# A change to a kernel

A Trainium2 kernel in Tile. Each change is traced through the code before it is run; then its result is given, and at the end why.

## The inputs

From the reference program:

~~~python
D_MODEL = 1024
BATCH = 1
SEQ = 256
DEPTH = 2
HEAD_DIM = 64
A_HEADS = 8
B_HEADS = 4
C_HEADS = 4
A_WIDTH = A_HEADS * HEAD_DIM
B_WIDTH = B_HEADS * HEAD_DIM
C_WIDTH = C_HEADS * HEAD_DIM
MIX_WIDTH = A_WIDTH + B_WIDTH + C_WIDTH
MOBA_BLOCK = 256
MOBA_TOPK = 3
MOBA_QCHUNK = 128
RET_CHUNK = 256
MLSTM_CHUNK = 128
PAD_MULT = 256
CONV_K = 4
RMS_EPS = 1e-6
HEAD_NORM_EPS = 1e-5
ROPE_BASE = 10000.0
SPLIT_SIZES = [A_WIDTH] * 4 + [B_WIDTH] * 4 + [C_WIDTH] * 5 + [C_HEADS, C_HEADS]
N_IN = sum(SPLIT_SIZES)
DEPTH_2 = 1
GRID_W = 64
D_MIX = D_MODEL
N_Q_HEADS = 8
N_KV_HEADS = 2
GQA_GROUP = N_Q_HEADS // N_KV_HEADS
ATTN_W = N_Q_HEADS * HEAD_DIM
KV_W = N_KV_HEADS * HEAD_DIM
LRU_W = D_MIX - ATTN_W
LRU_BLOCKS = 8
LRU_BW = LRU_W // LRU_BLOCKS
LRU_C = 8.0
CONV_W = 4
CONV_PAD_L = 2
ROPE_THETA = 10000.0
ROPE_HALF = HEAD_DIM // 2
Q_BLOCK = 128
N_EXPERTS = 32
TOP_K = 4
D_FF = D_MODEL
SWIGLU_ALPHA = 1.702
SWIGLU_LIMIT = 7.0
MOE_BLOCK = 256
NORM_EPS = 1e-5
def setup_inputs(seed=0):
    out = dict(first_inputs(seed))
    for name, value in second_inputs(seed + 1).items():
        if name != "x":
            out[name + "_2"] = value
    return out
def setup_inputs(seed=0):
    import zlib
    import numpy as np
    out = dict(_drawn_inputs(seed))
    spreads = {}
    factors = {'b_gate_2': 8.0, 'b_up_2': 24.172, 'b_down_2': 8.0}
    for name, (base, spread) in spreads.items():
        noise = np.random.default_rng([zlib.crc32(name.encode()), seed]).standard_normal(out[name].shape)
        drawn = base * np.exp(spread * noise) if base else spread * noise
        out[name] = __import__('jax').numpy.asarray(drawn.astype(out[name].dtype))
    for name, factor in factors.items():
        out[name] = (out[name] * factor).astype(out[name].dtype)
    return out
~~~

## The kernel

This version passes the check below. Parts that the changes do not touch are left out, as marked.

~~~python
from collections import deque
from contextlib import ExitStack
import numpy as np
import concourse.bass as bass
import concourse.tile as tile
from concourse import mybir
F32 = mybir.dt.float32
F32R = mybir.dt.float32r
I32 = mybir.dt.int32
AF = mybir.ActivationFunctionType
OP = mybir.AluOpType
AX = mybir.AxisListType
NEG = -1e30
CAP = 64
LOOK = 3
def _cols(v):
    return np.asarray(v).reshape(-1, 128).T
def _col_layout():
    at, off = {}, 0
# ... lines 20 to 22 left out
    ):
        at[name] = (off, n)
        off += n
    return at, off
# ... lines 27 to 31 left out
def _constants():
# ... lines 33 to 35 left out
    def add(name, a):
        a = np.asarray(a, f).reshape(128, -1)
        CST[name] = (sum(b.shape[1] for b in parts), a.shape[1])
        parts.append(a)
    add("ident", np.eye(128))
# ... lines 41 to 54 left out
    th = (f(1) / (f(10000.0) ** np.linspace(0, 1, 32, dtype=f))).astype(f)
    ang = pos[:, :, None] * th
# ... lines 57 to 60 left out
    add("ccos", np.concatenate([np.cos(a) for a in rc for _ in range(2)], axis=2))
# ... lines 62 to 64 left out
    add("owner", np.where(p[:, None] // 32 == p[None, :] // 32, p[:, None] % 32, -1))
    return np.ascontiguousarray(np.concatenate(parts, axis=1), dtype=f)
# ... lines 67 to 69 left out
SEC2 = [("q", 0, 512), ("kv", 512, 256), ("lx", 768, 512), ("lg", 1280, 512)]
SPLIT2 = "AV VV AV VG AV AG AG AG VG AG VG VV AG AG VG VG VG VG VV AV AG AG VV VV".split()
def _prep(i):
    a = {k: np.asarray(v) for k, v in i.items()}
    z = {}
    def tiles(w, c, n):
        return np.ascontiguousarray(w[:, c:c + n].reshape(2, 4, 128, n).transpose(0, 2, 1, 3).reshape(2, 128, 4 * n))
    for l in range(2):
        for name, c, n in SEC1:
            z[f"w{l}_{name}"] = tiles(a["w_in"][l], c, n)
        for h in range(2):
            z[f"w{l}_o{h}"] = tiles(a["w_out"][l], 512 * h, 512)
    w2 = a["w_in_2"][0]
    heads = np.concatenate([np.arange(64) + 64 * h for h in (0, 4, 1, 5, 2, 6, 3, 7)])
    for name, c, n in SEC2:
        z[f"w2_{name}"] = tiles(w2[:, heads] if name == "q" else w2, c, n)
    for h in range(2):
        z[f"w2_o{h}"] = tiles(a["w_out_2"][0], 512 * h, 512)
    for name in ("w_gate_2", "w_up_2", "w_down_2"):
        w = a[name][0].reshape(32, 4, 2, 128, 1024).transpose(0, 1, 3, 2, 4)
        z[name] = np.ascontiguousarray(w).reshape(32, 4, 128, 2048)
    z["w_router"] = a["w_router_2"][0].reshape(8, 128, 32).transpose(1, 0, 2).reshape(128, 256)
    bd = np.zeros((128, 2, 2, 4, 128), np.float32)
    for g, name in enumerate(("lru_wa_2", "lru_wi_2")):
        w = a[name][0]
        for h in range(2):
            bd[64 * h:64 * h + 64, :, g, :, 64 * h:64 * h + 64] = w[:, h::2].transpose(2, 0, 1, 3)
# ... lines 97 to 103 stand in the diff
        c[:, COLS[name][0] + off:COLS[name][0] + off + v.shape[1]] = v
    for l in range(2):
        put(f"norm{l}", a["norm_w"][l])
        put(f"y{l}", a["ret_norm_w"][l])
        put(f"y{l}", a["mlstm_norm_w"][l], 2)
        put(f"cw{l}", a["conv_w"][l])
        put(f"cb{l}", a["conv_b"][l])
    put("n1g", a["norm1_g_2"][0])
    put("final", a["final_norm_w"])
    put("cw2", a["conv_w_2"][0])
    put("cb2", a["conv_b_2"][0])
    put("ba", a["lru_ba_2"][0])
    put("bi", a["lru_bi_2"][0])
    put("lam", a["lru_lam_2"][0])
    put("og", a["attn_out_g_2"][0])
    put("og", a["lru_out_g_2"][0], 4)
    put("n2g", a["norm2_g_2"][0])
    put("slotp", np.arange(128) % 64)
    z["cols"] = c
    z["rows"] = np.concatenate([a["final_norm_w"], a["final_g_2"], a["gate_bias"][0], a["gate_bias"][1],
                                a["q_norm_g_2"][0], a["k_norm_g_2"][0], a["b_router_2"][0]])[None, :]
    z["x"] = np.ascontiguousarray(a["x"].reshape(2, 128, 1024).transpose(1, 0, 2))
    z["const"] = CONST
    return {k: np.ascontiguousarray(v) for k, v in z.items()}
class _Chains:
    def __init__(self):
        self.now, self.chains = 0, []
    def add(self, *steps, after=None):
        if after is not None and after in self.chains:
            after[0].extend(steps)
# ... lines 134 to 154 left out
def _build(tc, T, out):
    nc = tc.nc
    V, S, G, PE = nc.vector, nc.scalar, nc.gpsimd, nc.tensor
    ctx = ExitStack()
    keep = ctx.enter_context(tc.tile_pool(name="keep", bufs=1))
    small = ctx.enter_context(tc.tile_pool(name="small", bufs=2))
    big = ctx.enter_context(tc.tile_pool(name="big", bufs=1))
# ... lines 162 to 164 left out
    def sections(prefix, secs, pairs):
        for n, _, c in secs:
            for h in range(2):
                seq.extend([(len(order), 0), (len(order), 1)])
                order.append((f"{prefix}_{n}", h, c))
        at = {}
        for p in pairs:
            h = p // 4
            for c in range(2):
                if (c, h) not in at:
                    at[c, h] = len(order)
                    order.append((f"{prefix}_o{c}", h, 512))
                seq.append((at[c, h], p % 4 // 2))
# ... lines 178 to 185 left out
    def give(*slots):
        free.extend(slots)
        while free and nxt[0] < len(order):
# ... lines 189 to 192 left out
            for o in range(0, 4, m):
                nc.sync.dma_start(t[:, o * n:(o + m) * n], T[name][ix][:, o * n:(o + m) * n])
            loaded[nxt[0]] = (t, i)
            nxt[0] += 1
    def release(i):
        give(loaded.pop(i)[1])
# ... lines 199 to 201 left out
    nc.scalar.dma_start(cst[:, :128], T["const"][:, CST["ident"][0]:CST["ident"][0] + 128])
    for hf in range(2):
        nc.sync.dma_start(x[:, hf, :], T["x"][:, hf, :])
    nc.scalar.dma_start(cols, T["cols"])
    ident, before, slots, owner = (cst[:, o:o + 128] for o in range(0, 512, 128))
    give(0, 1, 2, 3)
    one = keep.tile([128, 256], F32, name="one")
    V.memset(one, 1.0)
    rbc = keep.tile([128, 256], F32, name="rbc")
    def col(name, j, n=1):
        return cols[:, COLS[name][0] + j:COLS[name][0] + j + n]
    def load_const(d, name):
        o, n = CST[name]
        nc.sync.dma_start(d, T["const"][:, o:o + n])
    def load_row(d, name, q=None):
        o, n = ROWS[name]
        (q or nc.scalar).dma_start(d, T["rows"][0:1, o:o + n].to_broadcast([128, n]))
    def sm(name, *shape, dt=F32, bufs=None):
        return small.tile([128, *shape], dt, name=name, bufs=bufs or 2)
    def rsqrt(y, v, n, room=None):
        i, t = room or (sm("rs_i", 20, dt=I32)[:, :n], sm("rs_t", 20)[:, :n])
        V.tensor_scalar(i, v.bitcast(I32), 1, None, op0=OP.arith_shift_right)
        V.tensor_scalar(y.bitcast(I32), i, -1.0, float(0x5F3759DF), op0=OP.mult, op1=OP.add)
        for _ in range(3):
# ... lines 226 to 228 left out
    def rstd(y, ss, n, width, eps):
        v = sm("ms", 20)[:, :n]
        V.tensor_scalar(v, ss, 1.0 / width, eps, op0=OP.mult, op1=OP.add)
# ... lines 232 to 234 left out
        V.tensor_scalar(s, y, 2.0, None, op0=OP.add)
        V.reciprocal(s, s)
        V.tensor_tensor(s, s, y, op=OP.mult)
        V.tensor_tensor(s2, s, s, op=OP.mult)
# ... lines 239 to 241 left out
        V.scalar_tensor_tensor(p, p, 1.0, s, op0=OP.add, op1=OP.mult)
        V.tensor_scalar(p, p, 2.0, None, op0=OP.mult)
        return p
    def sum_sq(ss, src, junk, on_act):
        if on_act:
            S.activation(junk, src, AF.Square, accum_out=ss)
        else:
            V.tensor_tensor_reduce(junk, src, src, 1.0, 0.0, OP.mult, OP.add, ss)
    p1 = ExitStack()
    ps = p1.enter_context(tc.tile_pool(name="ps", bufs=1, space=bass.MemoryType.PSUM))
    mid = p1.enter_context(tc.tile_pool(name="mid", bufs=2))
    def bank(tag, bufs=1):
        return ps.tile([128, 512], F32, name=tag, bufs=bufs)
    npj = [0]
    def pj(s=None):
        npj[0] += 1
        return bank("pj" + (s or "ab"[(npj[0] - 1) // 2 % 2]), 2)
    def sc():
        return bank("sc", 2)
# ... lines 261 to 266 left out
    def split_chunk():
# ... lines 268 to 276 left out
        if eh == "A":
            S.activation(h, w, AF.Copy)
        else:
            V.tensor_copy(h, w)
        (V if el == "V" else G).tensor_tensor(lo, w, h.bitcast(F32), op=OP.subtract)
        chunks.append((h, lo))
        done[i] = done.get(i, 0) + 1
        if done[i] == 2:
            release(i)
# ... lines 286 to 290 left out
    def mm3(d, ah, al, bh, bl, start, stop):
        PE.matmul(d, ah, bh, start=start, stop=False, skip_group_check=True)
        PE.matmul(d, ah, bl, start=False, stop=False, skip_group_check=True)
        PE.matmul(d, al, bh, start=False, stop=stop, skip_group_check=True)
    def sec_tok(a, n=512, s=None):
        t = [pj(s), pj(s)]
        for c in range(4):
            h, lo = next_chunk()
            for k in range(2):
                kt = 2 * c + k
                for hf in range(2):
                    q = slice(128 * hf, 128 * hf + 128)
# ... lines 303 to 305 left out
    def sec_feat(a, s=None):
        t = [pj(s), pj(s)]
        for c in range(4):
            h, lo = next_chunk()
            for k in range(2):
                kt = 2 * c + k
                for fb in range(4):
                    f = slice(128 * fb, 128 * fb + 128)
# ... lines 314 to 317 left out
    def split_T(t, dst, kt, g):
        S.activation(dst[0][:, kt, :], t, AF.Copy, scale=g)
        V.scalar_tensor_tensor(dst[1][:, kt, :], t, g, dst[0][:, kt, :].bitcast(F32), op0=OP.mult, op1=OP.subtract)
    def to_T(src, dst, kt, gain):
        t = two(bank("tr"))
        for i in range(2):
            for hf in range(2):
                PE.transpose(t[:, i, 128 * hf:128 * hf + 128], src(kt + i, hf), ident)
# ... lines 326 to 329 left out
    last = [None]
    def x_T(hf, t=None):
        if t is None:
            t = [two(bank("tr")), two(bank("pv")), two(sc()), two(sc())]
        for kt in range(8):
            last[0] = PE.transpose(t[kt // 2][:, kt % 2, 128 * hf:128 * hf + 128], x[:, hf, 128 * kt:128 * kt + 128], ident)
        return t
    def x_stats(eps, junk, bc=True, on_act=False):
        ss, r, rh = sm("ss", 2), sm("rr", 2), sm("rh", 2)
        for hf in range(2):
            sum_sq(ss[:, hf:hf + 1], x[:, hf, :], junk[:, hf, :], hf or on_act)
        rstd(r, ss, 2, 1024, eps)
        V.tensor_scalar(rh, r, 0.5, None, op0=OP.mult)
# ... lines 343 to 345 left out
    def spread(r):
        def step():
            t = bank("tr")
            for hf in range(2):
                PE.matmul(t[:, 128 * hf:128 * hf + 128], r[:, hf:hf + 1].to_broadcast([128, 128]), ident, start=True, stop=True)
            S.activation(rbc, t[:, 0:256], AF.Copy)
        todo.add((3, step))
    def out_proj(yT, pairs):
        t = [[pj(), pj()] for _ in range(2)]
        for j, p in enumerate(pairs[:-1]):
            if j == 2:
                todo.flush()
            for c in range(2):
                h, lo = next_chunk()
                for k in range(2):
                    for hf in range(2):
                        q = slice(128 * hf, 128 * hf + 128)
# ... lines 363 to 366 left out
        for hf in range(2):
            q = slice(128 * hf, 128 * hf + 128)
# ... lines 369 to 372 left out
        for hf in range(2):
# ... lines 374 to 376 left out
    def silu2(dst, src):
        t = mid.tile([128, 512], F32, name="th")[:, :src.shape[-1]]
        S.activation(t, src, AF.Tanh, scale=0.5)
        V.scalar_tensor_tensor(dst, t, 1.0, src, op0=OP.add, op1=OP.mult)
    def gate2(dst, src, r):
        t = mid.tile([128, 512], F32, name="t2")[:, :src.shape[-1]]
        S.activation(t, src, AF.Copy, scale=r)
        silu2(dst, t)
    def head_norm(y, gate, dst):
        v, g = (u.rearrange("p a (h d) -> p (a h) d", d=64) for u in (y, gate))
        st = {}
        def centre():
# ... lines 389 to 391 left out
            V.tensor_tensor(v, v, s1[:, :, None].to_broadcast([128, 8, 64]), op=OP.subtract)
            st["sq"] = mid.tile([128, 512], F32, name="t2")
            S.activation(st["sq"], y.rearrange("p a b -> p (a b)"), AF.Square)
        def scale():
# ... lines 396 to 398 left out
            G.tensor_tensor(g, g, r[:, :, None].to_broadcast([128, 8, 64]), op=OP.mult)
        def gated():
            V.scalar_tensor_tensor(dst, y, 0.5, gate, op0=OP.mult, op1=OP.mult)
        return [(1, centre), (2, scale), (3, gated)]
# ... lines 403 to 405 left out
    gbs = sm("gb", 2, 8, bufs=1)
# ... lines 407 to 413 left out
    nc.sync.dma_start(s21[:, :1920], T["const"][:, o:o + 1920])
    nc.sync.dma_start(s22[:, :1152], T["const"][:, o + 1920:o + 3072])
    nc.sync.dma_start(cst[:, 128:], T["const"][:, CST["before"][0]:CST["before"][0] + 384])
# ... lines 417 to 419 left out
    def hybrid(l, xt):
        hT, yT = parts(8), parts(10)
        for kt in range(8):
            split_T(xt[kt // 2][:, kt % 2, :], hT, kt, col(f"norm{l}", kt))
# ... lines 424 to 430 left out
        rt, bT = two(t13[:, 0:1024]), four(t13[:, 1024:2048])
# ... lines 432 to 442 left out
        def scores_T(pp, kT, qT, factor, w, k0):
            c0, n = (256, 128) if k0 else (0, 256)
            t = [sc(), sc()]
            for i in range(2):
                for b in range(2):
                    p = slice(64 * b, 64 * b + 64)
# ... lines 449 to 464 left out
        def gates1():
# ... lines 466 to 468 left out
            S.activation(a, a, AF.Exp, scale=-1.0)
            p = log1p(a.rearrange("p a b -> p (a b)"), 8)
            V.tensor_scalar(m, f, 0.0, None, op0=OP.min)
            V.tensor_tensor(f, m, two(p), op=OP.subtract)
        def gates2():
            t = bank("tr")
            for k in range(2):
                for hf in range(2):
                    o = 256 * k + 128 * hf
                    PE.transpose(t[0:4, o:o + 128], st["gz"][:, hf, 4 * k:4 * k + 4], ident)
            g4 = mid.tile([4, 512], F32, name="t2")
            S.activation(g4, t[0:4, :], AF.Copy)
            m = mid.tile([4, 4, 256], F32, name="apr")
            st["sm"] = m
            V.tensor_tensor_scan(m[:, 0, :], one[0:4, :], g4[:, 256:512], 0.0, OP.mult, OP.add)
            V.tensor_tensor(m[:, 1, :], g4[:, 0:256], m[:, 0, :], op=OP.subtract)
            V.tensor_tensor_scan(m[:, 2, :], one[0:4, :], m[:, 1, :], 0.0, OP.mult, OP.max)
            V.tensor_tensor(m[:, 3, :], m[:, 0, :], m[:, 2, :], op=OP.add)
        def gates3():
            t = bank("tr")
            for k, s in ((0, 1), (1, 3)):
                for hf in range(2):
                    o = 8 * k + 4 * hf
                    PE.transpose(t[:, o:o + 4], st["sm"][:, s, 128 * hf:128 * hf + 128], ident[0:4, 0:4])
            st["uc"], st["fl"] = sm("uc", 8), sm("fl", 8)
            V.tensor_copy(st["uc"], t[:, 0:8])
            S.activation(st["fl"], t[:, 8:16], AF.Exp, scale=-1.0)
        def gates4(i):
            t = two(sc())
            uc = st["uc"]
            for j in range(2):
                h = 2 * i + j
                PE.matmul(t[:, j, :], ident[0:4, h:h + 1].to_broadcast([4, 128]), st["sm"][:, 2, :], start=True, stop=True)
            for j in range(2):
                h = 2 * i + j
                V.scalar_tensor_tensor(wx[:, h, 0:256], t[:, j, :], uc[:, h:h + 1], mask, op0=OP.subtract, op1=OP.add)
                V.scalar_tensor_tensor(wx[:, h, 256:384], t[:, j, 128:256], uc[:, 4 + h:5 + h], mask[:, 0:128],
                                       op0=OP.subtract, op1=OP.add)
            S.activation(wx[:, 2 * i:2 * i + 2, :], wx[:, 2 * i:2 * i + 2, :], AF.Exp, scale=-1.0)
        def c_mix(hf):
            t = bank("pv")[:, :260].rearrange("p (h d) -> p h d", d=65)
# ... lines 510 to 515 left out
            V.tensor_tensor(heads(hc[:, hf, :]), t[:, :, 0:64], q[:, :, None].to_broadcast([128, 4, 64]), op=OP.mult)
            G.tensor_tensor(hc[:, hf, :], hc[:, hf, :], co[:, hf, :], op=OP.mult)
        def b_T(j):
            t = two(bank("tr"))
            for i in range(2):
                for hf in range(2):
                    PE.transpose(t[:, i, 128 * hf:128 * hf + 128], rt[:, hf, 128 * (2 * j + i):128 * (2 * j + i) + 128], ident)
            S.activation(bT[:, 2 * j:2 * j + 2, :], t, AF.Copy)
        def b_mix():
            t = bank("pv")
# ... lines 526 to 530 left out
            S.activation(hb.rearrange("p a b -> p (a b)"), t, AF.Copy)
        def a_scores(hf, g):
# ... lines 533 to 536 left out
            for i in range(2):
                for b in range(2):
                    p = slice(64 * b, 64 * b + 64)
                    PE.matmul(t[b][:, 256 * i:256 * i + n], aq[p, 2 * g + i, 128 * hf:128 * hf + 128], ak[p, 2 * g + i, 0:n],
                              start=True, stop=True)
            mx, su = sm("amx", 4), sm("asum", 4, bufs=4)
# ... lines 543 to 551 left out
        def a_trans(hf, g, kb):
            t = bank("tr")
            for j in range(4):
                PE.transpose(t[:, 128 * j:128 * j + 128], st["pr", hf, g][:, j, 128 * kb:128 * kb + 128], ident)
# ... lines 556 to 558 left out
            else:
                S.activation(d, t, AF.Copy)
        def a_mix(hf):
            t = bank("pv")
# ... lines 563 to 569 left out
            G.tensor_tensor(g, g, q[:, :, None].to_broadcast([128, 8, 64]), op=OP.mult)
            V.scalar_tensor_tensor(y[:, hf, 0:512], t, 0.5, gA[:, hf, :], op0=OP.mult, op1=OP.mult)
        V.memset(cv[:, :, :, 64:65], 1.0)
        t = sec_tok(hT)
        for hf in range(2):
            S.activation(cv[:, hf, :, 0:64], heads(t[hf][:, 0:256]), AF.Copy, scale=r[:, hf:hf + 1])
            S.activation(co[:, hf, :], t[hf][:, 256:512], AF.Tanh, scale=rh[:, hf:hf + 1])
        G.tensor_scalar(co, co, 0.5, 0.5, op0=OP.mult, op1=OP.add)
        t = sec_feat(hT)
        rb = rbc[:, None, :].to_broadcast([128, 2, 256])
# ... lines 580 to 583 left out
        t = sec_tok(hT, 264)
        gz = sm("gz", 2, 8)
        st["gz"] = gz
        for hf in range(2):
# ... lines 588 to 593 left out
        t = sec_tok(hT)
        todo.finish(c_conv)
        for hf in range(2):
            s, o = heads(t[hf]), heads(rt[:, hf, :])
            cs = rcos[:, None, 64 * hf:64 * hf + 64].to_broadcast([128, 8, 64])
# ... lines 599 to 601 left out
            for a, b in ((0, 32), (32, 0)):
                V.scalar_tensor_tensor(heads(r1)[:, :, a:a + 32], s[:, :, b:b + 32], r[:, hf:hf + 1],
                                       sn[:, :, a:a + 32].to_broadcast([128, 8, 32]), op0=OP.mult, op1=OP.mult)
            G.tensor_tensor(rt[:, hf, :], rt[:, hf, :], r1, op=OP.add)
# ... lines 606 to 608 left out
        todo.add((2, c_last), after=c_sc)
        st["b_T"] = todo.add((3, lambda: b_T(0)), (1, lambda: b_T(1)))
        t = sec_tok(hT)
        for hf in range(2):
            S.activation(bv[:, hf, :], t[hf][:, 0:256], AF.Copy, scale=r[:, hf:hf + 1])
# ... lines 614 to 618 left out
        t = sec_feat(hT)
        for i in range(2):
            V.scalar_tensor_tensor(aq[:, 2 * i:2 * i + 2, :], t[i], 0.125, rb, op0=OP.mult, op1=OP.mult)
        t = sec_feat(hT)
# ... lines 623 to 628 left out
        t = sec_tok(hT)
        for hf in range(2):
            gate2(gA[:, hf, :], t[hf], r[:, hf:hf + 1])
        t = sec_tok(hT)
        todo.flush()
        for hf in range(2):
            S.activation(av[:, hf, :], t[hf], AF.Copy, scale=r[:, hf:hf + 1])
        todo.add((2, lambda: a_mix(0)), (1, lambda: a_mix(1)), (3, lambda: to_T(ysrc, yT, 0, None)), (1, lambda: to_T(ysrc, yT, 2, None)))
        out_proj(yT, PAIRS1)
    def mixer(xt):
        hT, yT = parts(8), parts(10)
        gain = sm("gain", 8, bufs=1)
        V.tensor_tensor(gain, col("n1g", 0, 8), col("final", 0, 8), op=OP.mult)
        for kt in range(8):
            split_T(xt[kt // 2][:, kt % 2, :], hT, kt, gain[:, kt:kt + 1])
# ... lines 644 to 647 left out
        t13, t14, t15, t16, t17, t18, t21, t22, t23 = (slot(i) for i in (13, 14, 15, 16, 17, 18, 21, 22, 23))
# ... lines 649 to 656 left out
        la = [four(t18[:, 1024:2048]), four(t22[:, 1024:2048])]
        li = [four(t22[:, 0:1024]), four(t23[:, 0:1024])]
        lt = [four(t23[:, 1024:2048]), four(t17[:, 0:1024])]
        lw = t21.rearrange("p (d g b f) -> p d g b f", d=2, g=2, b=4)
        nc.scalar.dma_start(t21, T["lru_w"])
        load_const(flat(cc), "ccos")
        load_const(flat(cs), "csin")
        lam, hb = sm("lam", 3, 8, bufs=1), sm("hb", 2, 8, bufs=1)
        l, m4 = col("lam", 0, 8), lam[:, 1, :]
        V.scalar_tensor_tensor(lam[:, 0, :], l, -1.0, l, op0=OP.mult, op1=OP.max)
        S.activation(lam[:, 0, :], lam[:, 0, :], AF.Exp, scale=-1.0)
        p = log1p(lam[:, 0, :], 8)
        V.tensor_scalar(m4, l, -1.0, 0.0, op0=OP.mult, op1=OP.max)
        V.tensor_tensor(m4, m4, p, op=OP.add)
        V.tensor_scalar(m4, m4, 4.0, None, op0=OP.mult)
# ... lines 672 to 674 left out
        for j, g in enumerate(("qg", "kg")):
            gr = t17[:, 1536 + 64 * j:1600 + 64 * j]
            load_row(gr, g)
            G.tensor_tensor(ct[:, j], cc, gr[:, None, :].to_broadcast([128, 2, 64]), op=OP.mult)
            for c in range(0, 64, 16):
                o = c + 16 if c % 32 == 0 else c - 16
                G.tensor_tensor(sn[:, j, :, c:c + 16], cs[:, :, c:c + 16], gr[:, None, o:o + 16].to_broadcast([128, 2, 16]),
                                op=OP.mult)
        st = {}
        def conv(b):
            w = lambda j: col("cw2", 4 * j + b)
            V.tensor_scalar(xc[:, b, :], cx[:, b, :], w(2), col("cb2", b), op0=OP.mult, op1=OP.add)
            for j, d, c in ((0, slice(2, 256), slice(0, 254)), (1, slice(1, 256), slice(0, 255)), (3, slice(0, 255), slice(1, 256))):
                V.scalar_tensor_tensor(xc[:, b, d], cx[:, b, c], w(j), xc[:, b, d], op0=OP.mult, op1=OP.add)
        def gate_pre(d, b):
# ... lines 690 to 693 left out
            a, i, tt = la[d][:, b, :], li[d][:, b, :], lt[d][:, b, :]
            S.activation(a, t[:, 0, :], AF.Tanh, scale=0.5, bias=hb[:, 0, j:j + 1])
            S.activation(i, t[:, 1, :], AF.Tanh, scale=0.5, bias=hb[:, 1, j:j + 1])
            S.activation(tt, a, AF.Tanh, scale=lam[:, 1, j:j + 1], bias=lam[:, 1, j:j + 1])
            S.activation(a, a, AF.Exp, scale=lam[:, 2, j:j + 1], bias=lam[:, 2, j:j + 1])
        def scan_in(d):
            a, i, tt, q = flat(la[d]), flat(li[d]), flat(lt[d]), flat(hs[d])
            V.scalar_tensor_tensor(i, i, 1.0, flat(xc), op0=OP.add, op1=OP.mult)
            G.tensor_tensor(q, a, a, op=OP.mult)
            V.scalar_tensor_tensor(tt, q, 1.0, tt, op0=OP.add, op1=OP.mult)
            S.activation(tt, tt, AF.Sqrt, scale=0.25)
            (V if d else G).tensor_tensor(i, i, tt, op=OP.mult)
        def scan(d):
            for b in range(4):
                o = slice(None, None, -1) if d else slice(None)
                V.tensor_tensor_scan(hs[d][:, b, o], la[d][:, b, o], li[d][:, b, o], 0.0, OP.mult, OP.add)
        qn = sm("qn", 2, 10, bufs=1)
        def rope():
            v, (s1, o) = qk.rearrange("p a (h d) -> p a h d", d=64), (two(u[:, 0:1280]) for u in (flat(y), t14))
            ss, sq = sm("qs", 2, 10, bufs=1), t14[:, 1280:1920]
            for hf in range(2):
                S.activation(sq, qk[:, hf, :], AF.Square)
                V.tensor_reduce(ss[:, hf, :], heads(sq), axis=AX.X, op=OP.add)
            for hf in range(2):
                for j, h0, n in ((0, 0, 8), (1, 8, 2)):
                    h = slice(h0, h0 + n)
                    V.tensor_tensor(heads(s1[:, hf, :])[:, h, :], v[:, hf, h, :], ct[:, j, hf, :][:, None, :].to_broadcast([128, n, 64]),
# ... lines 721 to 723 left out
                    for b in range(2):
                        V.tensor_tensor(o4[:, :, :, b, :], v4[:, :, :, 1 - b, :], s4[:, None, :, b, :].to_broadcast([128, n, 2, 16]),
                                        op=OP.mult)
                V.tensor_tensor(qk[:, hf, :], s1[:, hf, :], o[:, hf, :], op=OP.add)
            rstd(flat(qn), flat(ss), 20, 64, 1e-6)
            for hf in range(2):
                k = v[:, hf, 8:10, :]
                V.tensor_tensor(k, k, qn[:, hf, 8:10, None].to_broadcast([128, 2, 64]), op=OP.mult)
        def rope_T(blocks):
            t = bank("tr")
            for i, b in enumerate(blocks):
                for hf in range(2):
                    o = 256 * i + 128 * hf
                    PE.transpose(t[:, o:o + 128], qk[:, hf, 128 * b:128 * b + 128], ident)
            n = len(blocks)
            S.activation(aT[:, blocks[0]:blocks[0] + n, :], t[:, :256 * n].rearrange("p (a b) -> p a b", b=256), AF.Copy,
                         scale=0.125 if blocks[0] < 4 else 1.0)
        def scores(hf, g):
            pr = mid.tile([128, 4, 256], F32, name="apr")
            mx, su = sm("amx", 4), sm("asum", 4, bufs=4)
            st["pr", hf, g], st["sum", hf, g] = pr, su
            for b in range(2):
                t, p = sc(), slice(64 * b, 64 * b + 64)
# ... lines 747 to 751 left out
                for i in range(2):
                    j = 2 * i + b
                    S.activation(pr[:, j, :], t[:, 256 * i:256 * i + 256], AF.Exp, bias=mx[:, j:j + 1],
                                 scale=qn[:, hf, 4 * g + j:4 * g + j + 1], accum_out=su[:, j:j + 1])
        def trans(hf, g, kb):
            t = bank("tr")
            for j in range(4):
                PE.transpose(t[:, 128 * j:128 * j + 128], st["pr", hf, g][:, j, 128 * kb:128 * kb + 128], ident)
# ... lines 760 to 762 left out
            else:
                S.activation(d, t, AF.Copy)
        def mixed(hf):
            t = bank("pv")
# ... lines 767 to 775 left out
            for b in range(2):
                V.tensor_tensor(heads(y[:, hf, 256 * b:256 * b + 256]), heads(t[:, 256 * b:256 * b + 256]),
                                q[:, b::2][:, :, None].to_broadcast([128, 4, 64]), op=OP.mult)
        def out_norm(c):
            ss, q = sm("oss", 2), sm(f"orr{c}", 2, bufs=1)
            jk = t13 if c else flat(mid.tile([128, 4, 256], F32, name="apr"))
            for hf in range(2):
                sum_sq(ss[:, hf:hf + 1], y[:, hf, 512 * c:512 * c + 512], jk[:, 512 * hf:512 * hf + 512], hf)
            rstd(q, ss, 2, 512, 1e-5)
# ... lines 785 to 787 left out
        rb = rbc[:, None, :].to_broadcast([128, 2, 256])
        def s_lx():
            t = sec_feat(hT, "b")
            for i in range(2):
                V.tensor_tensor(cx[:, 2 * i:2 * i + 2, :], t[i], rb, op=OP.mult)
        def s_q():
            t = sec_tok(hT, s="b")
            for hf in range(2):
                S.activation(qk[:, hf, 0:512], t[hf], AF.Copy, scale=r[:, hf:hf + 1])
        def s_kv():
            t = sec_tok(hT, 256, "a")
            for hf in range(2):
                S.activation(qk[:, hf, 512:640], t[hf][:, 0:128], AF.Copy, scale=r[:, hf:hf + 1])
                S.activation(va[:, hf, :], t[hf][:, 128:256], AF.Copy, scale=r[:, hf:hf + 1])
        def s_lg():
            t = sec_tok(hT, s="a")
            for hf in range(2):
                g = gl[:, hf, :]
                u, z = (mid.tile([128, 512], F32, name=n) for n in ("t2", "th"))
                S.activation(z, t[hf], AF.Copy, scale=r[:, hf:hf + 1])
                S.activation(u, z, AF.Square)
                V.tensor_scalar(u, u, 0.044715, 1.0, op0=OP.mult, op1=OP.add)
                G.tensor_tensor(u, z, u, op=OP.mult)
                S.activation(u, u, AF.Tanh, scale=0.7978845608028654)
                V.scalar_tensor_tensor(g, u, 1.0, z, op0=OP.add, op1=OP.mult)
        def lru_out(hf):
            t = bank("pv")
            for b in range(4):
                PE.transpose(t[:, 128 * b:128 * b + 128], hs[0][:, b, 128 * hf:128 * hf + 128], ident)
# ... lines 817 to 825 left out
        for hf, order in ((0, ((0, 0), (0, 1), (1, 0), (1, 1))), (1, ((0, 0), (1, 0), (1, 1), (0, 1)))):
# ... lines 827 to 853 left out
        for c in (PAIRS2[0] // 4, PAIRS2[2] // 4):
            t = [[pj(), pj()] for _ in range(2)]
            for p in (4 * c, 4 * c + 2):
                w = [next_chunk(), next_chunk()]
                for hf in range(2):
                    q = slice(128 * hf, 128 * hf + 128)
# ... lines 860 to 869 left out
    def two_norms():
        u, fg, junk = two(slot(12)), slot(23)[:, 0:1024], slot(23)[:, 1024:2048]
        load_row(fg, "final")
        ss, v, q = (sm(n, 4, bufs=1) for n in ("ss4", "v4", "r4"))
        for hf in range(2):
            V.tensor_tensor(u[:, hf, :], x[:, hf, :], fg, op=OP.mult)
            S.activation(junk, x[:, hf, :], AF.Square, accum_out=ss[:, hf:hf + 1])
            S.activation(junk, u[:, hf, :], AF.Square, accum_out=ss[:, 2 + hf:3 + hf])
        V.tensor_scalar(v[:, 0:2], ss[:, 0:2], 1.0 / 1024, 1e-6, op0=OP.mult, op1=OP.add)
        V.tensor_scalar(v[:, 2:4], ss[:, 2:4], 1.0 / 1024, None, op0=OP.mult)
        V.scalar_tensor_tensor(v[:, 2:4], v[:, 0:2], 1e-5, v[:, 2:4], op0=OP.mult, op1=OP.add)
        rsqrt(q, v, 4)
        for hf in range(2):
# ... lines 883 to 885 left out
    def busy(ins, n, t):
        with tc.issue_after(ins.ins) if ins else ExitStack():
            for _ in range(n):
                PE.matmul(t[:, 0:128], one[:, 0:128], one[:, 0:128], start=True, stop=True)
    for l in range(2):
        if not l:
            busy(None, 6, bank("pjb", 2))
        t = x_T(0)
        x_T(1, t)
        if not l:
            busy(last[0], 8, bank("pjb", 2))
        hybrid(l, t)
    t = x_T(0)
    x_T(1, t)
    mixer(t)
    p1.close()
    ps = ctx.enter_context(tc.tile_pool(name="pm", bufs=1, space=bass.MemoryType.PSUM))
    ew = ctx.enter_context(tc.tile_pool(name="ew", bufs=1))
    bias = ew.tile([128, 2, 512], F32R, name="bias")
    gates, rank = (sm(n, 2, 32, bufs=1) for n in ("gates", "rank"))
    count = small.tile([1, 32], I32, name="count", bufs=1)
    t22, t23 = slot(22), slot(23)
    xh = slot(12).rearrange("p (a b) -> p a b", a=2)
    def yw(dt):
        t = ew.tile([128, 1024], dt, name="yw")
        return t[:, 0:512], t[:, 512:1024]
    raw = ew.tile([128, 1024], F32, name="yw")[:, 0:512]
# ... lines 913 to 921 stand in the diff
        lg, mr = (t22[:, o:o + 72].rearrange("p (a b) -> p a b", a=2) for o in (1312, 1384))
        mask, m8, sel, nv = (t22[:, o:o + n].rearrange("p (a b) -> p a b", a=2)
                             for o, n in ((1456, 64), (1520, 16), (1536, 16), (1552, 4)))
        nc.scalar.dma_start(wr, T["w_router"])
        load_row(br, "br")
        nc.scalar.dma_start(raw, T["bias"])
        r, _ = x_stats(1e-5, xh, False, True)
        tt = [bank(n) for n in ("a00", "a01", "a10", "a11")]
        x_T(0, [two(t) for t in tt])
        x_T(1, [two(t) for t in tt])
        for kt in range(8):
            t = two(tt[kt // 2])[:, kt % 2, :]
            if kt % 2:
                V.tensor_scalar(xT[:, kt, :], t, col("n2g", kt), None, op0=OP.mult)
            else:
                S.activation(xT[:, kt, :], t, AF.Copy, scale=col("n2g", kt))
        for hf in range(2):
            V.tensor_scalar(xh[:, hf, :], x[:, hf, :], r[:, hf:hf + 1], None, op0=OP.mult)
        t = G1
        for hf in range(2):
# ... lines 942 to 948 stand in the diff
        for hf in range(2):
            V.scalar_tensor_tensor(lg[:, hf, 0:32], t[:, 32 * hf:32 * hf + 32], r[:, hf:hf + 1], br, op0=OP.mult, op1=OP.add)
            V.max(m8[:, hf, :], lg[:, hf, 0:32])
            V.tensor_copy(sel[:, hf, 0:4], m8[:, hf, 0:4])
            V.match_replace(mr[:, hf, :], sel[:, hf, :], lg[:, hf, :], 100.0 * NEG)
            V.tensor_tensor(mask[:, hf, :], mr[:, hf, 0:32], lg[:, hf, 0:32], op=OP.not_equal)
            V.tensor_scalar(nv[:, hf, 0:1], m8[:, hf, 0:1], -1.0, None, op0=OP.mult)
            S.activation(gates[:, hf, :], lg[:, hf, 0:32], AF.Exp, bias=nv[:, hf, 0:1])
            V.scalar_tensor_tensor(gates[:, hf, :], gates[:, hf, :], 1.0, mask[:, hf, :], op0=OP.mult, op1=OP.mult,
                                   accum_out=nv[:, hf, 1:2])
            V.reciprocal(nv[:, hf, 1:2], nv[:, hf, 1:2])
            V.tensor_scalar(gates[:, hf, :], gates[:, hf, :], nv[:, hf, 1:2], None, op0=OP.mult)
        t = U1
        PE.matmul(t[:, 0:32], before, mask[:, 0, :], start=True, stop=True)
        PE.matmul(t[:, 32:64], one[:, 0:128], mask[:, 0, :], start=True, stop=False)
# ... lines 964 to 983 stand in the diff
        V.tensor_copy(hi, gates)
        V.tensor_copy(d[:, 2:4, 0:32], hi.bitcast(F32))
        V.tensor_tensor(d[:, 2:4, 32:64], gates, hi.bitcast(F32), op=OP.subtract)
        for k in range(4):
            PE.transpose(t[0:64, 128 * k:128 * k + 128], d[:, k, :], ident)
        V.tensor_copy(rg, t[0:64, :])
# ... lines 990 to 1036 stand in the diff
                for k in range(2):
                    PE.matmul(d, own, bias[:, k, 256 * m:256 * m + 256], start=False, stop=False, skip_group_check=True)
            for q in range(4):
# ... lines 1040 to 1057 stand in the diff
        v = V.scalar_tensor_tensor(h, th, 1.0, h, op0=OP.add, op1=OP.mult)
        V.tensor_scalar(th, tt[1], 7.0, -7.0, op0=OP.min, op1=OP.max)
        V.scalar_tensor_tensor(h, th, 1.0, h, op0=OP.add, op1=OP.mult)
# ... lines 1061 to 1076 stand in the diff
                for j in range(2):
# ... lines 1078 to 1087 stand in the diff
                for c in range(2):
                    p = slice(64 * c, 64 * c + 64)
                    last[0] = PE.matmul(total[hf][c], back[p, 128 * hf:128 * hf + 128], yp[k][p, :], start=False, stop=stop and k == 1,
                              skip_group_check=True)
# ... lines 1092 to 1162 stand in the diff
def kernel(**inputs):
    import concourse.bacc as _bacc
    from concourse.bass_utils import run_bass_kernel_spmd as _run
    nc = _bacc.Bacc("TRN2", target_bir_lowering=False, num_devices=1)
    arrays = {f"in_{k}_dram": v for k, v in _prep(inputs).items()}
    args = {k[3:-5]: nc.dram_tensor(k, v.shape, mybir.dt.from_np(v.dtype), kind="ExternalInput").ap() for k, v in arrays.items()}
    o = nc.dram_tensor("out_0_dram", _OUTS[0][0], F32, kind="ExternalOutput").ap()
    with tile.TileContext(nc) as tc:
        _build(tc, args, o)
    r = _run(nc, [arrays], core_ids=[0])
    return r.results[0]["out_0_dram"]
~~~

## The check

Each version is built for the chip and then run in the instruction-level simulator with its race detector on. The run must end, and the outputs must be finite and agree with the reference within bounds. A version can fail by a data race, a semaphore race, a deadlock, NaN or inf, wrong values, a read of memory that it has not written, or a refusal by the build. The simulator fills memory that was never written with NaN and refuses most reads of bytes that still belong to an earlier tile. Tile gives a tile its slot at its first write; tiles of one tag take their slots in the order in which the code first writes them, while other ready work may be reordered; a deadlock over slots is found when the kernel is built.

## Change 1, to the kernel above

~~~diff
--- before.py
+++ after.py
@@ -97,7 +97,7 @@
     z["lru_w"] = bd.reshape(128, 2048)
     b = np.stack([a["b_gate_2"][0], a["b_up_2"][0]], axis=1).reshape(32, 2, 4, 256).transpose(2, 0, 1, 3)
     z["bias"] = b.reshape(128, 512)
-    z["b_down"] = a["b_down_2"][0]
+    z["b_down"] = a["b_down_2"][0].reshape(32, 4, 256).transpose(1, 0, 2).reshape(128, 256)
     c = np.zeros((128, NCOLS), np.float32)
     def put(name, v, off=0):
         v = _cols(v)
@@ -913,9 +913,14 @@
     def split_bias():
         S.activation(bias[:, 0], raw, AF.Copy)
         V.tensor_tensor(bias[:, 1], raw, bias[:, 0].bitcast(F32), op=OP.subtract)
-    G1, U1 = bank("g"), bank("u")
+    G1, U1, M1, M2 = (bank(n) for n in ("g", "u", "m1", "m2"))
     for t in (G1, U1):
         V.memset(t[:, 256:512], 0.0)
+    for t in (M1, M2):
+        V.memset(t, 0.0)
+    eps = ew.tile([128, 1], F32, name="eps")
+    V.memset(eps, 1e-5)
+    nc.scalar.dma_start(rbc, T["b_down"])
     def router():
         xT = t23.rearrange("p (k t) -> p k t", k=8)
         wr, br = t22[:, 1024:1280], t22[:, 1280:1312]
@@ -942,7 +947,7 @@
             for kt in range(8):
                 ins = PE.matmul(t[:, 32 * hf:32 * hf + 32], xT[:, kt, 128 * hf:128 * hf + 128], wr.rearrange("p (k e) -> p k e", k=8)[:, kt, :],
                           start=kt == 0, stop=kt == 7)
-            busy(ins, 8 if hf else 4, bank("m2"))
+            busy(ins, 8 if hf else 4, M2)
         for k in range(4):
             V.memset(lg[:, :, 32 + k:33 + k], NEG * (k + 1))
             V.memset(sel[:, :, 4 + k:5 + k], NEG * (k + 1))
@@ -964,20 +969,18 @@
         PE.matmul(t[:, 32:64], before, mask[:, 1, :], start=False, stop=True)
         for hf in range(2):
             ins = PE.matmul(t[0:1, 64:96], one[:, 0:1], mask[:, hf, :], start=hf == 0, stop=hf == 1)
-        busy(ins, 4, bank("m2"))
+        busy(ins, 4, M2)
         V.scalar_tensor_tensor(rank, mask, -1000.0, t[:, 0:64].rearrange("p (a b) -> p a b", a=2), op0=OP.mult, op1=OP.add)
         V.tensor_scalar(rank, rank, 1000.0, None, op0=OP.add)
         V.tensor_copy(count, t[0:1, 64:96])
     router()
-    b_down = t22[0:32, 1024:2048]
-    nc.scalar.dma_start(b_down, T["b_down"])
     gain = cols[:, COLS["n2g"][0]:COLS["n2g"][0] + 8]
     xTs = [t22[:, o:o + 1024].rearrange("p (k n) -> p k n", k=8) for o in (0, 1024)]
-    hid, th, hT, hTm = (t23[:, o:o + 512] for o in range(0, 2048, 512))
+    hid, th, hT, hm1 = (t23[:, o:o + 512] for o in range(0, 2048, 512))
     hot = ew.tile([128, 2, 2, 64], F32, name="hot")
     rg, sel = ew.tile([64, 512], F32R, name="rg"), ew.tile([64, 32], F32R, name="sel")
     def rank_rows():
-        t, d = bank("m2"), ew.tile([128, 4, 64], F32, name="backm")
+        t, d = M2, ew.tile([128, 4, 64], F32, name="backm")
         hi = ew.tile([128, 2, 64], F32R, name="hj")[:, :, 0:32]
         V.memset(d[:, 0:2, 32:64], 0.0)
         V.tensor_copy(d[:, 0:2, 0:32], rank)
@@ -990,47 +993,49 @@
         for k in (0, 32):
             V.tensor_copy(sel[k:k + 32, :], ident[k:k + 32, k:k + 32])
     total = [[bank(f"a{hf}{c}") for c in range(2)] for hf in range(2)]
-    def last_bias():
-        t, gT = bank("m1"), one[0:32, :]
-        for hf in range(2):
-            PE.transpose(t[0:32, 128 * hf:128 * hf + 128], gates[:, hf, :], ident)
-        V.tensor_copy(gT, t[0:32, 0:256])
-        for hf in range(2):
-            for c in range(2):
-                PE.matmul(total[hf][c], gT[:, 128 * hf:128 * hf + 128], b_down[:, 512 * c:512 * c + 512], start=True, stop=False,
+    def last_bias(h):
+        if not h:
+            gx = ew.tile([128, 256], F32, name="backm").rearrange("p (a q) -> p a q", a=2)
+            V.tensor_copy(gx.rearrange("p a (q e) -> p a q e", q=4), gates[:, :, None, :].to_broadcast([128, 2, 4, 32]))
+            for hf in range(2):
+                PE.transpose(M1[:, 128 * hf:128 * hf + 128], gx[:, hf, :], ident)
+            V.tensor_copy(one, M1[:, 0:256])
+        for q in (h, h + 2):
+            p = slice(32 * q, 32 * q + 32)
+            for hf in range(2):
+                PE.matmul(total[hf][q // 2][:, 256 * h:256 * h + 256], one[p, 128 * hf:128 * hf + 128], rbc[p, :], start=False, stop=False,
                           skip_group_check=True)
     def one_hots(b):
         for hf in range(2):
             V.tensor_tensor(hot[:, hf], rank[:, hf, 2 * b:2 * b + 2, None].to_broadcast([128, 2, 64]),
                             slots[:, None, 0:64].to_broadcast([128, 2, 64]), op=OP.is_equal)
-    def places(e, j):
-        t, m = bank("m2"), "m" if j else ""
+    def places(e, j, at=None):
+        t, m = M2, "m" if j > 1 else ""
+        g, back = at or (ew.tile([128, 1], F32, name="g" + m, bufs=2), ew.tile([128, 256], F32R, name="back" + m, bufs=1 if j else 2))
         PE.matmul(t, sel[:, e:e + 1].to_broadcast([64, 128]), rg, start=True, stop=True)
-        back = ew.tile([128, 256], F32R, name="back" + m, bufs=1 if j else 2)
-        g = ew.tile([128, 1], F32, name="g" + m, bufs=2)
         V.tensor_scalar(back, t[:, 0:256], -64.0 * j, col("slotp", 0), op0=OP.add, op1=OP.is_equal)
         V.tensor_tensor_reduce(t[:, 256:512], back.bitcast(F32), t[:, 256:512], 1.0, 0.0, OP.mult, OP.add, g)
         return g, back
     def pick(b, q):
-        t = bank("m1").rearrange("p (k n) -> p k n", k=4)
+        t = M1.rearrange("p (k n) -> p k n", k=4)
         for i in range(4):
             kt = 4 * q + i
             for hf in range(2):
-                PE.matmul(t[:, i, :], xh[:, hf, 128 * kt:128 * kt + 128], hot[:, hf].rearrange("p e s -> p (e s)"), start=hf == 0, stop=hf == 1)
+                last[0] = PE.matmul(t[:, i, :], xh[:, hf, 128 * kt:128 * kt + 128], hot[:, hf].rearrange("p e s -> p (e s)"), start=hf == 0, stop=hf == 1)
         V.tensor_tensor(xTs[b % 2][:, 4 * q:4 * q + 4, :], t, gain[:, 4 * q:4 * q + 4, None].to_broadcast([128, 4, 128]), op=OP.mult)
     def pick_more(e, j, xT):
         r, hj = sm("rj", 2), ew.tile([128, 2, 64], F32, name="hj")
         V.tensor_scalar(r, rank[:, :, e], -64.0 * j, None, op0=OP.add)
         for hf in range(2):
             V.tensor_scalar(hj[:, hf, :], slots[:, 0:64], r[:, hf:hf + 1], None, op0=OP.is_equal)
-        t = bank("m1").rearrange("p (k n) -> p k n", k=8)
+        t = M1.rearrange("p (k n) -> p k n", k=8)
         for kt in range(8):
             for hf in range(2):
                 PE.matmul(t[:, kt, :], xh[:, hf, 128 * kt:128 * kt + 128], hj[:, hf, :], start=hf == 0, stop=hf == 1)
         xT = xT.rearrange("p (k n) -> p k n", k=8)
         V.tensor_tensor(xT, t, gain[:, :, None].to_broadcast([128, 8, 64]), op=OP.mult)
         return xT
-    def product(t, own, xT, w, m, j):
+    def product(t, own, xT, w, m, j, label=None, hint="LikelyTaken"):
         d = t[:, 256 * j:256 * j + 256]
         for kt in range(8):
             if kt == 6:
@@ -1040,18 +1045,8 @@
                 o = 1024 * (kt % 2) + 256 * q
                 last[0] = PE.matmul(d[32 * q:32 * q + 32, :], xT(kt, j), w[4 * m + kt // 2][:, o:o + 256], start=kt == 0, stop=kt == 7,
                                     skip_group_check=True)
-    def up(own, xT, w, n, j, label, between=None):
-        tt = [G1, U1]
-        for m in range(2):
-            product(tt[m], own, xT, w, m, 0)
-            if not m:
-                foresee(label, last[0], mybir.EngineType.PE, n > 64 * j + 32)
-            if between and not m:
-                between()
-        with tc.If(n > 64 * j + 32, label=label):
-            for m in range(2):
-                product(tt[m], own, xT, w, m, 1)
-        return tt
+                if label and not kt and not q:
+                    foresee(label, last[0], PEE, hint)
     def gated(tt, h, label=None):
         V.tensor_scalar(h, tt[0], 7.0, None, op0=OP.min)
         a = S.activation(th, h, AF.Tanh, scale=0.851)
@@ -1061,16 +1056,14 @@
         if label:
             foresee(label, v, mybir.EngineType.DVE)
             foresee(label, a, mybir.EngineType.Activation)
-    def turned(h, d):
-        t = G1
+    def turned(h, d, t):
         d = d.rearrange("p (j b q t) -> p j b q t", j=2, b=2, q=4)
         for c in range(4):
             PE.transpose(t[:, 128 * c:128 * c + 128], h[:, 128 * c:128 * c + 128], ident)
         S.activation(d[:, 0], t[:, 0:256], AF.Copy, scale=0.5)
         V.tensor_scalar(d[:, 1], t[:, 256:512], 0.5, None, op0=OP.mult)
         return d
-    def down(a, w, g):
-        t = U1
+    def down(a, w, t):
         for kt in range(8):
             q, b = divmod(kt, 2)
             for c in range(2):
@@ -1078,10 +1071,11 @@
                     o = 64 * c + 32 * j
                     PE.matmul(t[o:o + 32, :], a[:, j, b, q, :], w[8 + q][:, 1024 * b + 512 * c:1024 * b + 512 * c + 512],
                               start=kt == 0, stop=kt == 7, skip_group_check=True)
-        yp = yw(F32R)
-        S.activation(yp[0], t, AF.Copy, scale=g)
-        V.scalar_tensor_tensor(yp[1], t, g, yp[0].bitcast(F32), op0=OP.mult, op1=OP.subtract)
-        return yp
+        return t
+    def weighted(yp, t, g):
+        a = S.activation(yp[0], t, AF.Copy, scale=g)
+        v = V.scalar_tensor_tensor(yp[1], t, g, yp[0].bitcast(F32), op0=OP.mult, op1=OP.subtract)
+        return v, a
     def scatter(back, yp, stop=False):
         for hf in range(2):
             for k in range(2):
@@ -1092,71 +1086,106 @@
     def foresee(label, ins, engine, hint="LikelyTaken"):
         with tc.issue_after(ins.ins):
             tc.mark_branch_hint_location(label, hint=hint, engines=[engine])
-    def more(e, own, w, n, np, j):
-        with tc.If(n > CAP * j, label=f"more{e}_{j}"):
-            xT, hm = yw(F32)
-            xT = pick_more(e, j, xT)
+    def rest(e, own, w, n, j):
+        xT, hm = yw(F32)
+        xT = pick_more(e, j, xT)
+        hm = hm if j > 1 else hm1
+        f = lambda kt, k: xT[:, kt, 32 * k:32 * k + 32]
+        for m in range(2):
+            product((M1, M2)[m], own, f, w, m, 0)
+        with tc.If(n > CAP * j + 32):
+            for m in range(2):
+                product((M1, M2)[m], own, f, w, m, 1)
+        gated((M1, M2), hm)
+        if j > 1:
             g, back = places(e, j)
-            t = up(own, lambda kt, k: xT[:, kt, 32 * k:32 * k + 32], w, np, j, f"half{e}_{j}")
-            gated(t, hm)
-            scatter(back, down(turned(hm, hTm), w, g))
-            if j < 3:
-                more(e, own, w, n, np, j + 1)
+            a = turned(hm, th, M1)
+            t = down(a, w, M2)
+            yp = yw(F32R)
+            weighted(yp, t, g)
+            scatter(back, yp)
+        if j < 3:
+            with tc.If(n > CAP * (j + 1)):
+                rest(e, own, w, n, j + 1)
     one_hots(0)
     rank_rows()
+    none = ew.tile([128, 256], F32R, name="backm")[0:1, 0:128]
+    V.tensor_scalar(none, ident[0:1, :], 0.0, None, op0=OP.mult)
     for q in range(2):
         pick(0, q)
     split_bias()
-    back = None
     fr = t22[:, 0:1024]
+    PEE = mybir.EngineType.PE
+    def new_own(e):
+        own = ew.tile([128, 128], F32R, name="own", bufs=2)
+        V.tensor_scalar(own, owner, float(e), None, op0=OP.is_equal)
+        return own
+    own = new_own(0)
     for e in range(32):
         i0 = nsec + 12 * e
         w = [loaded[i0 + k][0] for k in range(12)]
         b, i = divmod(e, 2)
+        n = nc.values_load(count[0:1, e:e + 1], min_val=0, max_val=256, skip_runtime_bounds_check_because="a count of 256 tokens")
         if not i and b < 15:
             one_hots(b + 1)
         if e == 30:
             load_row(fr, "final2")
-        own = ew.tile([128, 128], F32R, name="own")
-        V.tensor_scalar(own, owner, float(e), None, op0=OP.is_equal)
-        np = nc.values_load(count[0:1, e:e + 1], engines=[mybir.EngineType.PE], min_val=0, max_val=256)
         xT = xTs[b % 2][:, :, 64 * i:64 * i + 64]
-        before_it, new = back, []
-        t = up(own, lambda kt, k: xT[:, kt, 32 * k:32 * k + 32], w, np, 0, f"half{e}_0", lambda: new.extend(places(e, 0)))
-        g, back = new
-        gated(t, hid, f"more{e}_1")
-        if not e:
-            last_bias()
+        f = lambda kt, k: xT[:, kt, 32 * k:32 * k + 32]
+        product(G1, own, f, w, 0, 0, f"one{e}", n > 32)
         if e:
-            scatter(before_it, yp)
-            foresee(f"more{e}_1", last[0], mybir.EngineType.PE)
+            scatter(back, yp)
+        else:
+            for hf in range(2):
+                for c in range(2):
+                    PE.matmul(total[hf][c], none, rg[0:1, :], start=True, stop=False, skip_group_check=True)
+        if e in (3, 5):
+            last_bias(e // 4)
+        g, back = places(e, 0)
+        product(U1, own, f, w, 1, 0)
+        with tc.If(n > 32, label=f"one{e}"):
+            product(G1, own, f, w, 0, 1, f"more{e}")
+            product(U1, own, f, w, 1, 1)
+            with tc.If(n > CAP, label=f"more{e}"):
+                rest(e, own, w, n, 1)
+        for k in range(8):
+            release(i0 + k)
+        gated((G1, U1), hid, f"down{e}")
         if b < 15:
             pick(b + 1, i)
-        a = turned(hid, hT)
-        n = nc.values_load(count[0:1, e:e + 1], min_val=0, max_val=256)
-        more(e, own, w, n, np, 1)
-        for k in range(8):
-            release(i0 + k)
-        yp = down(a, w, g)
+            foresee(f"down{e}", last[0], PEE)
+        a = turned(hid, hT, G1)
+        if e < 31:
+            next_own = new_own(e + 1)
+        t = down(a, w, U1)
+        yp = yw(F32R)
+        v, s = weighted(yp, t, g)
+        foresee(f"one{e + 1}", v, mybir.EngineType.DVE) if e < 31 else None
+        with tc.If(n > CAP, label=f"down{e}"):
+            scatter(back, yp)
+            places(e, 1, (g, back))
+            a = turned(hm1, th, M1)
+            t = down(a, w, M2)
+            weighted(yp, t, g)
         for k in range(8, 12):
             release(i0 + k)
+        own = next_own
     scatter(back, yp, True)
-    eps = t23[:, 1556:1557]
-    V.memset(eps, 1e-5)
-    junk, ss, v, rr, ri, rt = t23[:, 1024:1536], *(t23[:, o:o + 4] for o in range(1536, 1556, 4))
+    junk, ss, v, rr, ri, rt = t23[:, 0:512], *(t23[:, o:o + 4] for o in range(512, 532, 4))
     for hf in range(2):
         for c in range(2):
             d, o = x[:, hf, 512 * c:512 * c + 512], ss[:, 2 * hf + c:2 * hf + c + 1]
             V.tensor_tensor(d, d, total[hf][c], op=OP.add)
             S.activation(junk, d, AF.Square, accum_out=o)
-            V.scalar_tensor_tensor(v[:, hf:hf + 1], o, 1.0 / 1024, v[:, hf:hf + 1] if c else eps, op0=OP.mult, op1=OP.add)
-            G.tensor_tensor(xh[:, hf, 512 * c:512 * c + 512], d, fr[:, 512 * c:512 * c + 512], op=OP.mult)
     for hf in range(2):
         r, i, q = (a[:, hf:hf + 1] for a in (rr, ri, rt))
+        for c in range(2):
+            V.scalar_tensor_tensor(v[:, hf:hf + 1], ss[:, 2 * hf + c:2 * hf + c + 1], 1.0 / 1024, v[:, hf:hf + 1] if c else eps,
+                                   op0=OP.mult, op1=OP.add)
         rsqrt(r, v[:, hf:hf + 1], 1, (i.bitcast(I32), q))
-        a, b = xh[:, hf, 0:512], xh[:, hf, 512:1024]
-        S.activation(a, a, AF.Copy, scale=r)
-        V.tensor_scalar(b, b, r, None, op0=OP.mult)
+        for c in range(2):
+            o = slice(512 * c, 512 * c + 512)
+            V.scalar_tensor_tensor(xh[:, hf, o], x[:, hf, o], r, fr[:, o], op0=OP.mult, op1=OP.mult)
         nc.sync.dma_start(out[0, 128 * hf:128 * hf + 128, :], xh[:, hf, :])
     ctx.close()
 _OUTS = [((1, 256, 1024), "float32")]
~~~

### Trace

1. Hunks in order.
 - `b_down`: now [128, 256], row 32q+e holding columns 256q onward of expert e.
 - Setup: `G1, U1, M1, M2` become four lasting PSUM tiles, M1 and M2 zeroed; new tile `eps`; `rbc` receives `b_down`.
 - Router and `rank_rows`: `bank("m2")` becomes `M2`. The 1024-column `b_down` in `t22` goes. `hTm` becomes `hm1`.
 - `last_bias(h)`: two halves, through tag `backm`, `M1`, `one`, `rbc`.
 - `places`: optional `at`. `product`: hint arguments. `up` removed. `turned`, `down`, `weighted` take destinations.
 - `more` becomes `rest`; block 1's down projection moves to a later `If`.
 - Main loop: zeroing matmul with `none`, `own` with two buffers, new order.
 - Tail: scratch in `t23[:, 0:532]`, fused output.

2. PSUM. The `pm` tags are g, u, m1, m2, a00, a01, a10, a11: eight banks of 2 KiB, which is all of PSUM. The router's `tt` and the later `total` share the a-tags, and `tt` is read before `total` is first written. M1 and M2 never ask for a second slot, so no wait over slots arises there. All their accesses are on tracked tiles, so cross-engine order is Tile's.

3. `rbc` and `one`. Could the DMA into `rbc` overtake `rb` reads in `mixer`? Both name the same tile, so the write waits for those reads. The router calls `x_stats(1e-5, xh, False, True)`, with `bc` False; the guarded line is left out. `one` is overwritten at e=3 by `V.tensor_copy(one, M1[:, 0:256])`; its printed readers, the scans, `busy` and the router's counts, all come earlier. Shapes agree: [128, 256] both.

4. `last_bias` indices. `e in (3, 5)` gives e//4 = 0 and 1. For h=0, q=0 uses partitions 0:32 into `total[hf][0][:, 0:256]`, and q=2 uses 64:96 into `total[hf][1][:, 0:256]`. For h=1, q=1 and q=3 fill columns 256:512 of the two. Row 32q+e of `rbc` holds model columns 256q to 256q+255, which match. `gx` repeats the gates four times as (q e), so its transpose puts expert e at partition 32q+e. Correct, each quarter once.

5. Row tiles. The Trainium skill's PSUM page warns that two TensorE writes from different row tiles into one bank and quadrant collide. Within one call the targets are a00, a10 from the low rows and a01, a11 from the high rows: no bank gets two. The neighbouring `scatter` uses rows 64c to 64c+63 for `total[hf][c]`, so c=0 covers q=0,1 and c=1 covers q=2,3: same array rows for the same bank, hence conflicting row groups rather than free concurrency. The zeroing uses K=1 at row 0 for all four banks, and `places` and a full 128-row `product` follow before the first scatter at e=1. Is a row start of 96 legal (q=3)? The TensorE page lists 0/32/64/96 as start partitions, lhsT and rhs both start at 96, and K is 32. Closed as far as that page goes.

6. Zeroing. `none` is row 0 of `ident` times 0, F32R; `rg[0:1, :]` is finite after `rank_rows`. The product is zero over [128, 512], with `start=True`, so every column's written-bit is set in all four quadrants. Later matmuls all use `start=False`, so they add. The last `scatter(..., True)` ends the group. No later start touches those banks.

7. Tag `backm`, one buffer: `d` in `rank_rows`, then `none`, then possible j=2 or j=3 `back`, `gx` at e=3, and so on. `none`'s last read is printed before e=0's `If`. `gx`'s last read is the transpose before `places` at e=3. Each earlier tile is finished before the next is written in code order: no cycle.

8. Tag `yw`, one buffer. At e, `scatter(back, yp)` reads the old `yp` before the `If` in which `rest` writes its `xT`. For j=1 the result goes to `hm1`, so nothing of `yw` must outlive `rest`. For j=2, `xT` and `hm` are consumed before `yw(F32R)`, which is scattered before j=3. Then `yp` after `down(a, w, U1)` takes the slot. In the last `If`, scatter of block 0 precedes overwriting `yp`. Ordered.

9. Block 1 carried through `hm1` = `t23[:, 1536:2048]`. Does anything write there between? `hid` is 0:512, `th` 512:1024, `hT` 1024:1536; block 2 uses `hm` in `yw` and `th`. `hm1` survives. In the last `If`, `places(e, 1, (g, back))` rewrites `back` after its scatter and `g` after its first `weighted`; then `yp` holds block 1, scattered in the next trip, or by the final scatter at e=31. With n=200: blocks 2 and 3 scatter in `rest`, 0 in the `If`, 1 next trip. Every block is counted once. With n ≤ 64, `yp` holds block 0 and is scattered next trip.

10. Half products. `start` for j=1 clears bits in the bank, but j=0's group has finished in G1 and U1 and its data stay. With n ≤ 32 the second halves hold transposes or an older down result, or at e=0 the zeros of the setup: finite. In M1 they hold `pick` values; in M2 they hold `back`-weighted gates for j=1, block 1's product for j=2 and block 2's down result for j=3: finite. Unoccupied slots have g=0 and contribute zero.

11. Weights and `own`. Release of k=0..7 follows the `If` that uses them, and k=8..11 follows the last `If`. `own` has two slots: `new_own(e+1)` reuses that of e-1, whose reads are over. At e=31 `next_own` is still bound from e=30. `n` loads on all engines, which the nested `If` needs; the new keyword to `values_load` is a builder matter no printed line refutes.

12. `pick(b+1, i)` follows `gated((G1, U1), hid)`. M1's readers in `rest` precede it, and both halves for b+1 finish by the end of odd e. `fr` replaces `xTs[0]` at e=30, when b=15 uses `xTs[1]`. The old `b_down` region conflict is gone.

13. Tail. `ss, v, rr, ri, rt` take 512 to 531 in fours: five tiles. `eps` was set in setup. For c=0, v = ss/1024 + eps; c=1 adds the second. `x*r*fr` equals the former two-step scaling. `xh`'s former readers are the picks, all earlier. SBUF growth is about 512 bytes for `own` plus `eps`; the total cannot be formed.

14. Weighing: no wrong index, lost block or unordered access was found. The riskiest new access is block 1's delayed `hm1` with `back`, `g` and `yp` reused in the last `If`; `scatter(back, yp)` placed first there, together with `hm = hm if j > 1 else hm1`, closes it. Residual doubt lies with the builder: row start 96, the keyword and space. The forecast is a pass.

Verdict before the run: it passes the check (chance of passing: 77 in 100).

### Result

The version passed the check. It also gave the right result on a Trainium2 chip.

## Why change 1 passed

A near version read memory that it had not written, or went out of bounds:

~~~text
RuntimeError: Attempt to read data for psum tensor a00_4106 (id: 195) accessed memory that's potentially conflicting with
  - a00_4005 (line 254, 
~~~

From that version to this one:

~~~diff
--- before.py
+++ after.py
@@ -1010,10 +1010,7 @@
             V.tensor_tensor(hot[:, hf], rank[:, hf, 2 * b:2 * b + 2, None].to_broadcast([128, 2, 64]),
                             slots[:, None, 0:64].to_broadcast([128, 2, 64]), op=OP.is_equal)
-    at = [None]
-    def places(e, j):
+    def places(e, j, at=None):
         t, m = M2, "m" if j > 1 else ""
-        if j != 1:
-            at[0] = ew.tile([128, 1], F32, name="g" + m, bufs=2), ew.tile([128, 256], F32R, name="back" + m, bufs=1 if j else 2)
-        g, back = at[0]
+        g, back = at or (ew.tile([128, 1], F32, name="g" + m, bufs=2), ew.tile([128, 256], F32R, name="back" + m, bufs=1 if j else 2))
         PE.matmul(t, sel[:, e:e + 1].to_broadcast([64, 128]), rg, start=True, stop=True)
         V.tensor_scalar(back, t[:, 0:256], -64.0 * j, col("slotp", 0), op0=OP.add, op1=OP.is_equal)
@@ -1102,7 +1099,7 @@
         gated((M1, M2), hm)
         if j > 1:
+            g, back = places(e, j)
             a = turned(hm, th, M1)
             t = down(a, w, M2)
-            g, back = places(e, j)
             yp = yw(F32R)
             weighted(yp, t, g)
@@ -1113,4 +1110,6 @@
     one_hots(0)
     rank_rows()
+    none = ew.tile([128, 256], F32R, name="backm")[0:1, 0:128]
+    V.tensor_scalar(none, ident[0:1, :], 0.0, None, op0=OP.mult)
     for q in range(2):
         pick(0, q)
@@ -1137,4 +1136,8 @@
         if e:
             scatter(back, yp)
+        else:
+            for hf in range(2):
+                for c in range(2):
+                    PE.matmul(total[hf][c], none, rg[0:1, :], start=True, stop=False, skip_group_check=True)
         if e in (3, 5):
             last_bias(e // 4)
@@ -1161,7 +1164,7 @@
         with tc.If(n > CAP, label=f"down{e}"):
             scatter(back, yp)
+            places(e, 1, (g, back))
             a = turned(hm1, th, M1)
             t = down(a, w, M2)
-            places(e, 1)
             weighted(yp, t, g)
         for k in range(8, 12):
~~~

The change could most easily have broken at the first accumulation into `total`. The tiles `a00` to `a11` are asked for twice: as the router's `tt`, which `x_T` fills with transposes, and again as `total`. Every printed matmul of `last_bias` and `scatter` into `total` now has `start=False`, so it reads the bank it adds to.

The near version had no opening matmul. Its first trip skips the unconditional `scatter` (`if e:`), so the first touch of `total` was an accumulating `scatter`: the one at e=1, or one inside an `If` of e=0 if expert 0 had more than 64 tokens. The message fits: a read for `a00_4106` meets bytes of `a00_4005`, and the printed code asks for that tag only for the router's `tt` and, later, for `total`.

What keeps the passing version right is `PE.matmul(total[hf][c], none, rg[0:1, :], start=True, ...)` at e=0. `none` is a zero row of 128 columns and `rg` has 512, so each of the four banks is overwritten with zeros in full and its written-bits are set.

The rule on earlier tiles comes from the check and the message. The Trainium skill's PSUM page adds that a matmul without `first_mm` accumulates wherever the bit is set, and an fp32 transpose sets it, so stale router values would likely be added on a chip (not run).

The trace in hindsight. The forecast was right. Step 6 decided it: the `start=True` matmul with `none` covers [128, 512] in each bank before any add, though the step speaks of written-bits and does not say that these banks still hold the router's tile. Step 2 names the shared a-tags but closes only the order of `tt`'s reads. Step 14 calls the delayed `hm1` block the riskiest access; the near run failed at the first use of `total` instead.

Step 5 is wrong to put the first `scatter` at e=1: the code already holds scatters at e=0, in `rest` for j > 1, which runs when expert 0 has more than 128 tokens, and in the last `If`, which runs when it has more than 64. The `places` and the `product` that the step names come before those too, but what keeps the pair apart is that the zeroing (K=1) and the `scatter` (K=64) are not of one tiling mode, so its conclusion for this pair stands.

The pass settles the doubts on row start 96, the keyword of `values_load` and space. Step 3 rests partly on the left-out lines of `x_stats`. The number of tokens per expert is not printed, so which `If` bodies ran is not known.

To carry over. When a change turns the first matmul into a reused PSUM tag from `start=True` to accumulation, find the write that covers the whole new tile before the first `start=False` matmul reads it.
